# A change to a kernel

A Trainium2 kernel in Tile for eight cores. Each change is traced through the code before it is run; then its result is given, and at the end why.

## The inputs

From the reference program:

~~~python
D_MODEL = 2048
BATCH = 1
SEQ = 1024
DEPTH = 1
N_MIXERS = 2
EPS = 1e-6
CONV_WIDTH = 3
CONV_DIM = D_MODEL
GLA_HEADS = 4
GLA_KEY_DIM = D_MODEL // 2
GLA_VAL_DIM = D_MODEL
GLA_HEAD_K = GLA_KEY_DIM // GLA_HEADS
GLA_HEAD_V = GLA_VAL_DIM // GLA_HEADS
GLA_GATE_RANK = 16
GATE_LOGIT_NORMALIZER = 16.0
GLA_CHUNK = 64
GLA_IN_DIM = 2 * GLA_KEY_DIM + 2 * GLA_VAL_DIM + GLA_GATE_RANK
kernel_name = "hybrid_shortconv_gla_interleaved"
_drawn_inputs = setup_float32
def setup_float32(seed: int = 0) -> dict:
    key = jax.random.key(0)
    ks = jax.random.split(key, 16)
    nrm = lambda k, shape, s: jax.random.normal(k, shape, jnp.float32) * s
    return {
        "x": nrm(ks[0], (BATCH, SEQ, D_MODEL), 1.0),
        "norm0_w": 1.0 + nrm(ks[1], (D_MODEL,), 0.02),
        "conv0_w_in": nrm(ks[2], (D_MODEL, 4 * CONV_DIM), D_MODEL ** -0.5),
        "conv0_w_conv": nrm(ks[3], (CONV_DIM, CONV_WIDTH), CONV_WIDTH ** -0.5),
        "conv0_w_out": nrm(ks[4], (CONV_DIM, D_MODEL), CONV_DIM ** -0.5),
        "norm1_w": 1.0 + nrm(ks[5], (D_MODEL,), 0.02),
        "gla1_w_in": nrm(ks[6], (D_MODEL, GLA_IN_DIM), D_MODEL ** -0.5),
        "gla1_w_gk2": nrm(ks[7], (GLA_GATE_RANK, GLA_KEY_DIM), GLA_GATE_RANK ** -0.5),
        "gla1_b_gk2": nrm(ks[8], (GLA_KEY_DIM,), 0.01),
        "gla1_gn_w": 1.0 + nrm(ks[9], (GLA_HEAD_V,), 0.02),
        "gla1_w_out": nrm(ks[10], (GLA_VAL_DIM, D_MODEL), GLA_VAL_DIM ** -0.5),
        "norm_f_w": 1.0 + nrm(ks[11], (D_MODEL,), 0.02),
    }
def setup_float32(seed=0):
    import zlib
    import numpy as np
    out = dict(_drawn_inputs(seed))
    spreads = {}
    factors = {}
    for name, (base, spread) in spreads.items():
        noise = np.random.default_rng([zlib.crc32(name.encode()), seed]).standard_normal(out[name].shape)
        drawn = base * np.exp(spread * noise) if base else spread * noise
        out[name] = __import__('jax').numpy.asarray(drawn.astype(out[name].dtype))
    for name, factor in factors.items():
        out[name] = (out[name] * factor).astype(out[name].dtype)
    return out
def setup_inputs():
    return {k: jnp.asarray(v).astype(jnp.bfloat16) for k, v in setup_float32(0).items()}
~~~

## The kernel

This version passes the check below.

~~~python
import concourse.bass as bass
from concourse import mybir
from concourse.masks import make_identity
from concourse.libnrt import (
    PhysicalAddress,
    get_dma_mask_from_physical,
    logical_to_physical_core_id,
)
F32 = mybir.dt.float32
BF16 = mybir.dt.bfloat16
ACT = mybir.ActivationFunctionType
ALU = mybir.AluOpType
AX = mybir.AxisListType
ENG = mybir.EngineType
R = 8
T = 1024
D = 2048
P = 128
KT = D // P
HT = 512
LT = HT - 128
CW = D // R
WA = {6: 128, 7: 144}
EPS = 1e-6
RG = [list(range(8))]
ORDER = (1, 2, 3, 0)
K_OUTER = 12
def input_shard_spec():
    eight = ("core_a", "core_b", "hbm")
    return {"conv0_w_out": (None, eight), "conv0_w_conv": (eight, None)}
def kernel(tc, ins, outs):
    nc = tc.nc
    with tc.manual_schedule(engines={ENG.PE, ENG.DVE, ENG.Activation, ENG.Pool, ENG.SP}):
        _body(tc, nc, ins, outs)
def _body(tc, nc, ins, outs):
    x = ins["x"][0]
    w_in = ins["conv0_w_in"]
    w_out = ins["conv0_w_out"]
    w_conv = ins["conv0_w_conv"]
    n0 = ins["norm0_w"]
    nf = ins["norm_f_w"]
    out = outs[0][0]
    pid = nc.gpsimd.partition_id()
    with (
        tc.sbuf_pool(name="big", bufs=1) as big,
        tc.sbuf_pool(name="wk", bufs=2) as wk,
        tc.sbuf_pool(name="wo", bufs=3) as wob,
        tc.sbuf_pool(name="w3", bufs=4) as wo3,
        tc.psum_pool(name="ps", bufs=8) as ps,
    ):
        n0_t = wob.tile([1, D], BF16, name="ob")
        n0_f = big.tile([P, KT], F32, name="n0_f")
        wc_t = big.tile([P, 2, 3], BF16, name="wc_t")
        wc_f = big.tile([P, 2, 3], F32, name="wc_f")
        nf_b = big.tile([P, CW], BF16, name="nf_b")
        xT = [big.tile([P, KT, HT], BF16, name=f"xT{h}") for h in range(2)]
        wt = big.tile([P, KT, 4, CW], BF16, name="wt")
        wo = big.tile([P, KT, CW], BF16, name="wo")
        x_own = big.tile([P, T // P, CW], BF16, name="x_own")
        ones = big.tile([P, P], F32, name="ones")
        ident = big.tile([P, P], BF16, name="ident")
        warm = wk.tile([P, HT], BF16, name="warm")
        diag = big.tile([P, P], F32, name="diag")
        r_own = big.tile([P, P], F32, name="r_own")
        xo = wob.tile([P, D], BF16, name="ob")
        one = big.tile([1, 1], BF16, name="one")
        eps_t = big.tile([P, 1], F32, name="eps_t")
        tiny = big.tile([P, 1], F32, name="tiny")
        mhalf = big.tile([P, 1], F32, name="mhalf")
        PIECES = {"A": (0, HT, (0, 1)), "B0": (HT, HT, (0,)), "B1": (HT, LT, (1,)), "C1": (HT + LT, P, (1,))}
        NT = T // P
        y = {n: big.tile([P, len(c), t], BF16, name=f"y{n}") for n, (_, t, c) in PIECES.items()}
        ya = {n: big.tile([P, R, len(c), t], BF16, name=f"ya{n}") for n, (_, t, c) in PIECES.items()}
        fin = [big.tile([P, R, CW + (2 if t < NT - 2 else 4)], BF16, name=f"fin{t}") for t in range(NT)]
        dat = [f[:, :, 0:CW] if t < NT - 2 else f[:, :, 2 : 2 + CW] for t, f in enumerate(fin)]
        sums = [
            f[:, :, CW : CW + 1] if t < NT - 2 else f[:, :, 1 : CW + 3 : CW + 1] for t, f in enumerate(fin)
        ]
        msg = [f[:, :, 0 : CW + 1] for f in fin[: NT - 2]]
        msg += [fin[t][:, :, 1 : 2 + WA[t]] for t in (6, 7)]
        rest = {t: fin[t][:, :, 2 + WA[t] :] for t in (6, 7)}
        snd = {t: big.tile([P, CW - WA[t] + 2], BF16, name=f"snd{t}") for t in (6, 7)}
        cu = [big.tile([P, 2 + T], F32, name=f"cu{c}") for c in range(2)]
        r_b = big.tile([P, R, P], F32, name="r_b")
        r2_b = big.tile([P, T], F32, name="r2_b")
        r_f = r_b[:].rearrange("p r f -> p (r f)")
        def new():
            return ps.tile([P, HT], F32, name="mm")
        nc.vector.memset(warm[:], 0.0)
        nc.vector.memset(one[:], 1.0)
        nc.vector.memset(eps_t[:], EPS)
        nc.vector.memset(mhalf[:], -0.5)
        nc.vector.memset(ones[:], 1.0)
        for c in range(2):
            nc.vector.memset(cu[c][:, 0:2], 0.0)
        w_g = w_in.rearrange("k (g c) -> k g c", g=4)
        def load_w(eng, p, j):
            eng.dma_start(
                out=wt[:, j, :, :], in_=w_g[j * P : (j + 1) * P, :, bass.ds(p * CW, CW)]
            )
        def load_x(h, k, n):
            nc.sync.dma_start_transpose(
                out=xT[h][:, k : k + n, :], in_=x[h * HT : (h + 1) * HT, k * P : (k + n) * P]
            )
        nc.sync.dma_start(out=n0_t[:], in_=n0[:].unsqueeze(0))
        pid_act = nc.scalar.partition_id()
        for gs in (slice(1, 3), slice(0, 4, 3)):
            nc.scalar.dma_start(
                out=wt[:, 0, gs, :], in_=w_g[0:P, gs, bass.ds(pid_act * CW, CW)]
            )
        load_x(0, 0, 1)
        load_x(0, 1, 1)
        for k in range(2, KT, 2):
            load_x(0, k, 2)
        for q in range(0, KT, 4):
            load_x(1, q, 4)
        load_w(nc.gpsimd, pid, 1)
        make_identity(nc, ident[:])
        for j in range(2, KT):
            load_w(nc.gpsimd, pid, j)
            if j == 7:
                nc.gpsimd.dma_start(out=xo[:], in_=x[bass.ds(pid * P, P), :])
        with nc.allow_non_contiguous_dma(reason="small"):
            nc.gpsimd.dma_start(out=wc_t[:], in_=w_conv.rearrange("(c p) w -> p c w", p=P))
        pw = new()
        def warm_up(n, w=HT):
            for _ in range(n):
                nc.tensor.matmul(pw[:, 0:w], lhsT=warm[:, 0:P], rhs=warm[:, 0:w], start=True, stop=True)
        warm_up(4)
        pn = new()
        for k in range(KT):
            nc.tensor.matmul(
                pn[:, k : k + 1], lhsT=n0_t[:, k * P : (k + 1) * P], rhs=one[:], start=True, stop=True
            )
        warm_up(2)
        warm_up(1, 2 * P)
        nc.vector.tensor_copy(n0_f[:], pn[:, 0:KT])
        def scale_w(j):
            nc.vector.tensor_scalar(
                out=wt[:, j, :, :], in0=wt[:, j, :, :], scalar1=n0_f[:, j : j + 1],
                scalar2=None, op0=ALU.mult,
            )
        def own_rstd():
            sq = [wk.tile([P, 1], F32, name=n) for n in ("s1", "s2")]
            s3 = wk.tile([P, 1], F32, name="s3")
            for i in range(2):
                junk = wk.tile([P, HT], F32, name="zr")
                nc.scalar.activation(
                    junk[:].bitcast(BF16), xo[:, i * (D // 2) : (i + 1) * (D // 2)], ACT.Square,
                    accum_out=sq[i][:],
                )
            return sq, s3
        def mm_in(pt, g, c, t0, tn, ks):
            h, o = t0 // HT, t0 % HT
            for k in ks:
                nc.tensor.matmul(
                    pt[:, 0:tn], lhsT=wt[:, k, g, c * P : (c + 1) * P], rhs=xT[h][:, k, o : o + tn],
                    start=(k == 0), stop=(k == KT - 1),
                )
        class Mix:
            def __init__(self, c, t0, tn, dst):
                self.c, self.t0, self.tn, self.dst = c, t0, tn, dst
                self.rs, self.r2s = r_f[:, t0 : t0 + tn], r2_b[:, t0 : t0 + tn]
            def tmp(self, n):
                return wk.tile([P, HT], F32, name=n)[:, 0 : self.tn]
            def cc(self, p):
                self.cr = self.tmp("cr")
                nc.vector.tensor_tensor(self.cr, p[:, 0 : self.tn], self.r2s, op=ALU.mult)
            def u(self, p):
                v0, self.v1 = self.tmp("v0"), self.tmp("v1")
                c, tn, o = self.c, self.tn, 2 + self.t0
                v1 = self.v1
                nc.vector.tensor_tensor(cu[c][:, o : o + tn], p[:, 0:tn], self.cr, op=ALU.mult)
                nc.scalar.activation(v0, cu[c][:, o - 2 : o - 2 + tn], ACT.Copy, scale=wc_f[:, c, 0:1])
                self.beside_act()
                nc.vector.scalar_tensor_tensor(
                    v1, cu[c][:, o - 1 : o - 1 + tn], wc_f[:, c, 1:2], v0, op0=ALU.mult, op1=ALU.add
                )
                nc.vector.scalar_tensor_tensor(
                    v1, cu[c][:, o : o + tn], wc_f[:, c, 2:3], v1, op0=ALU.mult, op1=ALU.add
                )
                nc.vector.tensor_tensor(v1, v1, self.rs, op=ALU.mult)
            def z(self, p):
                zr = self.tmp("zr")
                nc.vector.tensor_tensor(zr, p[:, 0 : self.tn], self.rs, op=ALU.mult)
                nc.scalar.activation(zr, zr, ACT.Silu)
                nc.vector.tensor_tensor(self.v1, zr, self.v1, op=ALU.mult)
            def beside_act(self):
                pass
            def b(self, p):
                for d, lo, n in self.dst:
                    nc.vector.tensor_tensor(
                        d, p[:, lo : lo + n], self.v1[:, lo : lo + n], op=ALU.mult
                    )
            def step(self, g, p):
                (self.b, self.cc, self.u, self.z)[g](p)
            def gates(self, gs):
                for g in gs:
                    p = new()
                    mm_in(p, g, self.c, self.t0, self.tn, range(KT))
                    self.step(g, p)
        def lhs_y(tt, k):
            r, c = k // 2, k % 2
            if tt < 4:
                return ya["A"][:, r, c, tt * P : (tt + 1) * P]
            if c and tt == 7:
                return ya["C1"][:, r, 0, :]
            return ya["B1" if c else "B0"][:, r, 0, (tt - 4) * P : (tt - 3) * P]
        def mm_out(po, tt, ks, first, last, lo=0, n=CW):
            for i, k in enumerate(ks):
                nc.tensor.matmul(
                    po[:, 0:n], lhsT=lhs_y(tt, k), rhs=wo[:, k, lo : lo + n],
                    start=(first and i == 0), stop=(last and i == len(ks) - 1),
                )
        def pre_norm(po, tt, d, q, lo, w, added):
            if added:
                rs = po[:, 0:w]
            else:
                rs = wk.tile([P, CW], F32, name="rs")[:]
                nc.vector.tensor_tensor(rs, po[:, 0:w], x_own[:, tt, :], op=ALU.add)
            junk = wk.tile([P, CW], BF16, name="junk")
            with nc.allow_low_precision(reason="one rounding of the finished partial sum"):
                nc.scalar.activation(junk[:, 0:w], rs, ACT.Square, accum_out=q)
            nc.vector.tensor_tensor(d, rs, nf_b[:, lo : lo + w], op=ALU.mult)
        def rank0(*engines):
            for arm in tc.SwitchCoreId(engines, 128):
                if arm.logical % R == 0:
                    yield
        def stat(n):
            return wk.tile([P, 1], F32, name=n)[:]
        def scale_store(tt, ob, s3, cuts):
            o_v = out[tt * P : (tt + 1) * P, :].rearrange("p (r c) -> p r c", r=R)
            for lo, hi in zip(cuts, cuts[1:]):
                h = slice(lo, hi)
                nc.vector.tensor_scalar(ob[:, h, :], dat[tt][:, h, :], s3, None, op0=ALU.mult)
                nc.sync.dma_start(out=o_v[:, h, :], in_=ob[:, h, :])
        def rstd_early(tt):
            t = wo3.tile([P, R], F32, name="tree")
            s3 = wo3.tile([P, 1], F32, name="s3p")[:]
            v = sums[tt].rearrange("p r o -> p (r o)")
            for _ in rank0(ENG.Pool):
                nc.gpsimd.tensor_tensor(t[:, 0:4], v[:, 0:4], v[:, 4:8], op=ALU.add)
                nc.gpsimd.tensor_tensor(t[:, 4:6], t[:, 0:2], t[:, 2:4], op=ALU.add)
                nc.gpsimd.tensor_tensor(t[:, 6:7], t[:, 4:5], t[:, 5:6], op=ALU.add)
                nc.gpsimd.tensor_scalar(t[:, 7:8], t[:, 6:7], 1.0 / D, EPS, op0=ALU.mult, op1=ALU.add)
                nc.gpsimd.tensor_tensor(s3, t[:, 7:8], mhalf[:], op=ALU.pow)
            return s3
        def out_buf():
            return wob.tile([P, R, CW], BF16, name="ob")
        def finish_early(tt, ob, s3, cuts=(0, R)):
            for _ in rank0(ENG.DVE, ENG.SP):
                scale_store(tt, ob, s3, cuts)
        def finish_late(tt):
            sq, rs, ob = stat(f"sq{tt}"), stat(f"rs{tt}"), out_buf()
            for _ in rank0(ENG.DVE, ENG.Activation, ENG.SP):
                if tt == 6:
                    nc.vector.tensor_copy(rest[tt][:, 0, :], snd[tt][:])
                nc.vector.tensor_reduce(sq, sums[tt], axis=AX.XY, op=ALU.add)
                nc.scalar.activation(rs, sq, ACT.Abs_reciprocal_sqrt, scale=1.0 / D, bias=eps_t[:])
                scale_store(tt, ob, rs, (0, 2, 4, R))
        for gs in (slice(1, 3), slice(0, 4, 3)):
            nc.vector.tensor_scalar(
                out=wt[:, 0, gs, :], in0=wt[:, 0, gs, :], scalar1=n0_f[:, 0:1], scalar2=None, op0=ALU.mult
            )
        for k in range(1, 9):
            scale_w(k)
        sq, s3 = own_rstd()
        nc.vector.tensor_scalar(s3[:], sq[0][:], sq[1][:], 1.0 / D, op0=ALU.add, op1=ALU.mult)
        nc.vector.tensor_scalar(s3[:], s3[:], EPS, None, op0=ALU.add)
        nc.gpsimd.tensor_tensor(s3[:], s3[:], mhalf[:], op=ALU.pow)
        nc.vector.tensor_scalar(diag[:], ident[:], s3[:], None, op0=ALU.mult)
        for k in range(9, KT):
            scale_w(k)
        nc.vector.tensor_copy(wc_f[:], wc_t[:])
        pt = {(g, c): new() for g in ORDER for c in range(2) if (g, c) != (0, 1)}
        for k in range(K_OUTER):
            for (g, c), t in pt.items():
                mm_in(t, g, c, 0, HT, [k])
            if k == 9:
                pr = new()
                nc.tensor.matmul(pr[:, 0:P], lhsT=ones[:], rhs=diag[:], start=True, stop=True)
                nc.scalar.activation(r_own[:], pr[:, 0:P], ACT.Copy)
                with tc.collective(replica_groups=RG, shared_outs=[r_b[:]], sems=1) as cc:
                    inc = cc.remote_dma_broadcast_einops(
                        r_b[:], r_own[:], remote_sem=cc.sems[0], repeat="R p f -> S p R f"
                    )
                    cc.wait_inc(cc.sems[0], inc, acquire=[r_b[:]])
                for h in range(2):
                    s = slice(h * HT, (h + 1) * HT)
                    nc.scalar.activation(r2_b[:, s], r_f[:, s], ACT.Square)
        for t in snd.values():
            nc.gpsimd.memset(t[:], 0.0)
        nc.gpsimd.dma_start(out=wo[:], in_=w_out.rearrange("(k p) c -> p k c", p=P))
        nc.gpsimd.dma_start(
            out=x_own[:], in_=x[:, bass.ds(pid * CW, CW)].rearrange("(t p) c -> p t c", p=P)
        )
        nc.gpsimd.dma_start(
            out=nf_b[:], in_=nf[bass.ds(pid * CW, CW)].unsqueeze(0).to_broadcast([P, CW])
        )
        with tc.collective(
            replica_groups=RG,
            shared_outs=[t[:] for t in ya.values()] + [t[:] for t in fin],
            sems=len(PIECES) + NT + 4,
        ) as cc:
            sem_y = dict(zip(PIECES, cc.sems))
            sem_f = cc.sems[len(PIECES) : -4]
            sem_r = dict(zip((6, 7), cc.sems[-4:-2]))
            sem_l = dict(zip((6, 7), cc.sems[-2:]))
            def gather_y(*names):
                inc = [
                    cc.remote_dma_broadcast_einops(
                        ya[n][:], y[n][:], remote_sem=sem_y[n], repeat="R p c t -> S p R c t"
                    )
                    for n in names
                ]
                for n, i in zip(names, inc):
                    cc.wait_inc(sem_y[n], i, acquire=[ya[n][:]])
            def arms():
                for arm in tc.SwitchCoreId([ENG.Pool]):
                    me = arm.logical % R
                    phys = [
                        logical_to_physical_core_id(arm.logical - me + q, arm.node_id_4, trn_type="TRN2")
                        for q in range(R)
                    ]
                    masks = [get_dma_mask_from_physical(q, phys[0]) for q in phys]
                    yield me, PhysicalAddress.from_phys(phys[0]), masks
            def send(tt, me, pa, masks):
                if me:
                    cc.remote_dma(
                        msg[tt][:, me, :], msg[tt][:, 0, :], remote_sem=sem_f[tt],
                        pid=pa.pnc, routing_id=pa.rid, dma_engine_mask=masks[me],
                    )
            def receive(tt, me, pa, masks):
                if me == 0:
                    cc.wait_inc(
                        sem_f[tt], sum(m.bit_count() for m in masks[1:]),
                        acquire=[msg[tt][:, 1:R, :]],
                    )
            def gather_f(tt):
                for where in arms():
                    send(tt, *where)
                    receive(tt, *where)
            def out_tile(tt):
                po = new()
                mm_out(po, tt, range(KT), True, True)
                pre_norm(po, tt, dat[tt][:, 0, :], sums[tt][:, 0, :], 0, CW, False)
            for g, c in sorted(pt, key=lambda gc: gc[1]):
                mm_in(pt[g, c], g, c, 0, HT, range(K_OUTER, KT))
            m = Mix(0, 0, HT, [(y["A"][:, 0, :], 0, HT)])
            for g in ORDER:
                m.step(g, pt[g, 0])
            m = Mix(1, 0, HT, [(y["A"][:, 1, :], 0, HT)])
            for g in ORDER[:3]:
                m.step(g, pt[g, 1])
            m.gates([0])
            gather_y("A")
            m = Mix(0, HT, HT, [(y["B0"][:, 0, :], 0, HT)])
            m.gates(ORDER)
            gather_y("B0")
            m = Mix(1, HT, LT, [(y["B1"][:, 0, :], 0, LT)])
            m.gates(ORDER)
            gather_y("B1")
            s3 = {}
            for tt in range(6):
                out_tile(tt)
                gather_f(tt)
                s3[tt] = rstd_early(tt)
                if tt >= 2:
                    finish_early(tt - 2, out_buf(), s3[tt - 2])
            m = Mix(1, HT + LT, P, [(y["C1"][:, 0, :], 0, P)])
            ob4 = out_buf()
            m.beside_act = lambda: finish_early(4, ob4, s3[4], (0, 4))
            m.gates(ORDER[:3])
            nc.scalar.activation(tiny[:], eps_t[:], ACT.Abs_reciprocal_sqrt)
            m.gates(ORDER[3:])
            gather_y("C1")
            finish_early(4, ob4, s3[4], (4, R))
            finish_early(5, out_buf(), s3[5])
            def last_even(tt, lo, n):
                po = new()
                nc.tensor.matmul(
                    po[:, 0:n], lhsT=ident[:], rhs=x_own[:, tt, lo : lo + n], start=True, stop=False
                )
                mm_out(po, tt, range(0, KT, 2), False, False, lo, n)
                return po
            def last_part(tt, lo, w):
                po = last_even(tt, lo, w)
                mm_out(po, tt, range(1, KT, 2), False, True, lo, w)
                return po
            def norm_a(tt):
                w = WA[tt]
                pre_norm(last_part(tt, 0, w), tt, dat[tt][:, 0, 0:w], sums[tt][:, 0, 0:1], 0, w, True)
            def norm_b(po, tt, dst):
                w = WA[tt]
                v = CW - w
                pre_norm(po, tt, dst[:, 0:v], dst[:, v : v + 1], w, v, True)
            norm_a(6)
            norm_b(last_part(6, WA[6], CW - WA[6]), 6, snd[6][:])
            norm_a(7)
            p7 = last_part(7, WA[7], CW - WA[7])
            for arm in tc.SwitchCoreId((ENG.DVE, ENG.Activation), 128):
                if arm.logical % R:
                    norm_b(p7, 7, snd[7][:])
            for where in arms():
                if where[0]:
                    for tt in (6, 7):
                        send(tt, *where)
                        inc = cc.remote_dma_broadcast_einops(
                            rest[tt], snd[tt][:], remote_sem=sem_r[tt],
                            repeat="R p f -> S p R f", local_sem=sem_l[tt],
                        )
            inc = inc * (R - 1) // R
            for tt in (6, 7):
                for where in arms():
                    receive(tt, *where)
                cc.wait_inc(sem_r[tt], inc, acquire=[rest[tt][:, 1:R, :]])
            finish_late(6)
            for _ in rank0(ENG.DVE, ENG.Activation):
                norm_b(p7, 7, rest[7][:, 0, :])
            finish_late(7)
            for where in arms():
                if where[0]:
                    for tt in (6, 7):
                        cc.wait_inc(
                            sem_l[tt], nc.gpsimd.remote_dma_broadcast_local_sem_inc,
                            acquire_for_writing=[snd[tt][:]], block_collective=True,
                        )
~~~

## The check

Each version is built for the chip and then run in the instruction-level simulator with its race detector on. The run must end, and the outputs must be finite and agree with the reference within bounds. A version can fail by a data race, a semaphore race, a deadlock, NaN or inf, wrong values, a read of memory that it has not written, or a refusal by the build. The simulator fills memory that was never written with NaN and refuses most reads of bytes that still belong to an earlier tile. Tile gives a tile its slot at its first write; tiles of one tag take their slots in the order in which the code first writes them, while other ready work may be reordered; a deadlock over slots is found when the kernel is built.

## Change 1, to the kernel above

~~~diff
--- before.py
+++ after.py
@@ -20,7 +20,7 @@
 HT = 512
 LT = HT - 128
 CW = D // R
-WA = {6: 128, 7: 144}
+CUTS = {6: (0, 128, CW), 7: (0, 112, 192, CW)}
 EPS = 1e-6
 RG = [list(range(8))]
 ORDER = (1, 2, 3, 0)
@@ -71,15 +71,18 @@
         NT = T // P
         y = {n: big.tile([P, len(c), t], BF16, name=f"y{n}") for n, (_, t, c) in PIECES.items()}
         ya = {n: big.tile([P, R, len(c), t], BF16, name=f"ya{n}") for n, (_, t, c) in PIECES.items()}
-        fin = [big.tile([P, R, CW + (2 if t < NT - 2 else 4)], BF16, name=f"fin{t}") for t in range(NT)]
-        dat = [f[:, :, 0:CW] if t < NT - 2 else f[:, :, 2 : 2 + CW] for t, f in enumerate(fin)]
-        sums = [
-            f[:, :, CW : CW + 1] if t < NT - 2 else f[:, :, 1 : CW + 3 : CW + 1] for t, f in enumerate(fin)
-        ]
-        msg = [f[:, :, 0 : CW + 1] for f in fin[: NT - 2]]
-        msg += [fin[t][:, :, 1 : 2 + WA[t]] for t in (6, 7)]
-        rest = {t: fin[t][:, :, 2 + WA[t] :] for t in (6, 7)}
-        snd = {t: big.tile([P, CW - WA[t] + 2], BF16, name=f"snd{t}") for t in (6, 7)}
+        nsum = [1 if t < 6 else 2 * ((len(CUTS[t]) - 1 + 1) // 2) for t in range(NT)]
+        fin = [big.tile([P, R, CW + n + n % 2], BF16, name=f"fin{t}") for t, n in enumerate(nsum)]
+        dat = [f[:, :, 0:CW] for f in fin]
+        sums = [f[:, :, CW : CW + n] for f, n in zip(fin, nsum)]
+        msg = [f[:, :, 0 : CW + 1] if t < 6 else f[:, :, 0 : CUTS[t][1]] for t, f in enumerate(fin)]
+        rest, snd = {}, {}
+        for t, cuts in CUTS.items():
+            for i, lo in enumerate(cuts[1:-1], 1):
+                hi = cuts[i + 1] if i + 2 < len(cuts) else CW + nsum[t]
+                rest[t, i] = fin[t][:, :, lo:hi]
+                snd[t, i] = big.tile([P, hi - lo], BF16, name=f"snd{t}{i}")
+        last = {t: max(i for u, i in snd if u == t) for t in CUTS}
         cu = [big.tile([P, 2 + T], F32, name=f"cu{c}") for c in range(2)]
         r_b = big.tile([P, R, P], F32, name="r_b")
         r2_b = big.tile([P, T], F32, name="r2_b")
@@ -228,12 +231,12 @@
                     yield
         def stat(n):
             return wk.tile([P, 1], F32, name=n)[:]
-        def scale_store(tt, ob, s3, cuts):
+        def scale_store(tt, ob, s3, cuts, engines=(nc.sync,)):
             o_v = out[tt * P : (tt + 1) * P, :].rearrange("p (r c) -> p r c", r=R)
-            for lo, hi in zip(cuts, cuts[1:]):
+            for i, (lo, hi) in enumerate(zip(cuts, cuts[1:])):
                 h = slice(lo, hi)
                 nc.vector.tensor_scalar(ob[:, h, :], dat[tt][:, h, :], s3, None, op0=ALU.mult)
-                nc.sync.dma_start(out=o_v[:, h, :], in_=ob[:, h, :])
+                engines[i % len(engines)].dma_start(out=o_v[:, h, :], in_=ob[:, h, :])
         def rstd_early(tt):
             t = wo3.tile([P, R], F32, name="tree")
             s3 = wo3.tile([P, 1], F32, name="s3p")[:]
@@ -250,14 +253,22 @@
         def finish_early(tt, ob, s3, cuts=(0, R)):
             for _ in rank0(ENG.DVE, ENG.SP):
                 scale_store(tt, ob, s3, cuts)
-        def finish_late(tt):
-            sq, rs, ob = stat(f"sq{tt}"), stat(f"rs{tt}"), out_buf()
-            for _ in rank0(ENG.DVE, ENG.Activation, ENG.SP):
-                if tt == 6:
-                    nc.vector.tensor_copy(rest[tt][:, 0, :], snd[tt][:])
+        def finish_late(own):
+            st = {tt: (stat(f"sq{tt}"), stat(f"rs{tt}"), out_buf()) for tt in (6, 7)}
+            def rstd(tt):
+                sq, rs, _ = st[tt]
                 nc.vector.tensor_reduce(sq, sums[tt], axis=AX.XY, op=ALU.add)
                 nc.scalar.activation(rs, sq, ACT.Abs_reciprocal_sqrt, scale=1.0 / D, bias=eps_t[:])
-                scale_store(tt, ob, rs, (0, 2, 4, R))
+            def store(tt, cuts, engines=(nc.sync,)):
+                scale_store(tt, st[tt][2], st[tt][1], cuts, engines)
+            for _ in rank0(ENG.DVE, ENG.Activation, ENG.SP):
+                own(1)
+                rstd(6)
+                store(6, (0, 2))
+                own(2)
+                store(6, (2, 4, R))
+                rstd(7)
+                store(7, (0, 2, 4, R), (nc.sync, nc.scalar))
         for gs in (slice(1, 3), slice(0, 4, 3)):
             nc.vector.tensor_scalar(
                 out=wt[:, 0, gs, :], in0=wt[:, 0, gs, :], scalar1=n0_f[:, 0:1], scalar2=None, op0=ALU.mult
@@ -300,12 +311,12 @@
         with tc.collective(
             replica_groups=RG,
             shared_outs=[t[:] for t in ya.values()] + [t[:] for t in fin],
-            sems=len(PIECES) + NT + 4,
+            sems=len(PIECES) + NT + 2 * len(snd),
         ) as cc:
             sem_y = dict(zip(PIECES, cc.sems))
-            sem_f = cc.sems[len(PIECES) : -4]
-            sem_r = dict(zip((6, 7), cc.sems[-4:-2]))
-            sem_l = dict(zip((6, 7), cc.sems[-2:]))
+            sem_f = cc.sems[len(PIECES) :][:NT]
+            sem_r = dict(zip(snd, cc.sems[len(PIECES) + NT :]))
+            sem_l = dict(zip(snd, cc.sems[len(PIECES) + NT + len(snd) :]))
             def gather_y(*names):
                 inc = [
                     cc.remote_dma_broadcast_einops(
@@ -383,45 +394,56 @@
                 )
                 mm_out(po, tt, range(0, KT, 2), False, False, lo, n)
                 return po
-            def last_part(tt, lo, w):
-                po = last_even(tt, lo, w)
-                mm_out(po, tt, range(1, KT, 2), False, True, lo, w)
+            def even(tt, i):
+                lo, hi = CUTS[tt][i : i + 2]
+                return last_even(tt, lo, hi - lo)
+            def odd(po, tt, i):
+                lo, hi = CUTS[tt][i : i + 2]
+                mm_out(po, tt, range(1, KT, 2), False, True, lo, hi - lo)
                 return po
-            def norm_a(tt):
-                w = WA[tt]
-                pre_norm(last_part(tt, 0, w), tt, dat[tt][:, 0, 0:w], sums[tt][:, 0, 0:1], 0, w, True)
-            def norm_b(po, tt, dst):
-                w = WA[tt]
-                v = CW - w
-                pre_norm(po, tt, dst[:, 0:v], dst[:, v : v + 1], w, v, True)
-            norm_a(6)
-            norm_b(last_part(6, WA[6], CW - WA[6]), 6, snd[6][:])
-            norm_a(7)
-            p7 = last_part(7, WA[7], CW - WA[7])
+            def norm(po, tt, i, dst, q):
+                lo, hi = CUTS[tt][i : i + 2]
+                pre_norm(po, tt, dst[:, 0 : hi - lo], q[:, i : i + 1], lo, hi - lo, True)
+            def sum_sent(tt):
+                t = snd[tt, last[tt]]
+                return t[:, CW - CUTS[tt][-2] :]
+            norm(odd(even(6, 0), 6, 0), 6, 0, dat[6][:, 0, :], sum_sent(6))
+            norm(odd(even(6, 1), 6, 1), 6, 1, snd[6, 1], sum_sent(6))
+            nc.vector.tensor_copy(rest[6, 1][:, 0, :], snd[6, 1][:])
+            norm(odd(even(7, 0), 7, 0), 7, 0, dat[7][:, 0, :], sum_sent(7))
+            p7 = {i: odd(even(7, i), 7, i) for i in (1, 2)}
             for arm in tc.SwitchCoreId((ENG.DVE, ENG.Activation), 128):
                 if arm.logical % R:
-                    norm_b(p7, 7, snd[7][:])
+                    for i, po in p7.items():
+                        norm(po, 7, i, snd[7, i], sum_sent(7))
             for where in arms():
                 if where[0]:
-                    for tt in (6, 7):
-                        send(tt, *where)
+                    sent = -1
+                    for (tt, i), t in snd.items():
+                        if tt != sent:
+                            send(tt, *where)
+                            sent = tt
                         inc = cc.remote_dma_broadcast_einops(
-                            rest[tt], snd[tt][:], remote_sem=sem_r[tt],
-                            repeat="R p f -> S p R f", local_sem=sem_l[tt],
+                            rest[tt, i], t[:], remote_sem=sem_r[tt, i],
+                            repeat="R p f -> S p R f", local_sem=sem_l[tt, i],
                         )
             inc = inc * (R - 1) // R
             for tt in (6, 7):
                 for where in arms():
                     receive(tt, *where)
-                cc.wait_inc(sem_r[tt], inc, acquire=[rest[tt][:, 1:R, :]])
-            finish_late(6)
-            for _ in rank0(ENG.DVE, ENG.Activation):
-                norm_b(p7, 7, rest[7][:, 0, :])
-            finish_late(7)
+                for u, i in snd:
+                    if u == tt:
+                        cc.wait_inc(sem_r[u, i], inc, acquire=[rest[u, i][:, 1:R, :]])
+            def own(i):
+                lo, hi = CUTS[7][i : i + 2]
+                if i == 1:
+                    nc.vector.tensor_copy(sums[7][:, 0, 0:1], sum_sent(7)[:, 0:1])
+                norm(p7[i], 7, i, dat[7][:, 0, lo:hi], sums[7][:, 0, :])
+            finish_late(own)
             for where in arms():
                 if where[0]:
-                    for tt in (6, 7):
+                    for q, t in snd.items():
                         cc.wait_inc(
-                            sem_l[tt], nc.gpsimd.remote_dma_broadcast_local_sem_inc,
-                            acquire_for_writing=[snd[tt][:]], block_collective=True,
+                            sem_l[q], nc.gpsimd.remote_dma_broadcast_local_sem_inc,
+                            acquire_for_writing=[t[:]], block_collective=True,
                         )
~~~

### Trace

1. Hunks in the diff's order.
- `WA` becomes `CUTS`: tile 6 is cut at 128, tile 7 at 112 and 192.
- `fin`, `dat`, `sums`, `msg`, `rest` and `snd` are laid out again; `nsum` and `last` are new.
- `scale_store` takes a list of DMA engines.
- `finish_late(own)` handles tiles 6 and 7 inside one rank-0 arm.
- The semaphore count becomes `len(PIECES) + NT + 2 * len(snd)`, with new slices.
- The tail has `even`, `odd`, `norm`, `sum_sent`, `p7` as a dict, a send loop over `snd`, waits per (tt, i) and `own`.

2. Layout with numbers. `nsum` is 1 for t < 6. For t = 6, `len(CUTS[6])` is 3, so 2 * (3 // 2) = 2. For t = 7 the length is 4, so 2 * (4 // 2) = 4. The `fin` widths are 256 + 1 + 1 = 258 for t < 6, 258 for t = 6, and 260 for t = 7. `sums[6]` is columns 256:258 and `sums[7]` is columns 256:260. Tile 7 has three parts, so three partial sums and one pad column, 259.

3. Pieces.
- `rest[6, 1]` is 128:258, so `snd[6, 1]` is 130 wide.
- `rest[7, 1]` is 112:192, 80 wide.
- `rest[7, 2]` is 192:260, 68 wide.
- `msg[6]` is 0:128 and `msg[7]` is 0:112.
- Together these cover each row with no overlap.

The `snd` total is 278 elements, against 130 + 114 = 244 before, while `fin6` shrinks by 2 per rank. Growth is a few dozen bytes, so no space sum is needed.

4. Semaphores. 4 + 8 + 2 * 3 = 18. `sem_f` takes indices 4 to 11. `sem_r` zips the three keys with 12 to 14, since zip stops at the shorter side, and `sem_l` takes 15 to 17. All are distinct. Each of the seven non-zero ranks raises `sem_r[q]` once, and `inc * (R - 1) // R` scales the broadcast count for seven senders. The code reuses one `inc` for all three pieces. Before, it served widths 130 and 114 in the same way; the body of the broadcast is not printed, so nothing rests on it.

5. Sends and their sources. For tile 6, `norm(..., 6, 0, dat[6][:, 0, :], sum_sent(6))` puts its sum in `snd[6, 1]` column 128. Part 1 puts data in 0:128 and its sum in 129. Is everything sent written? Yes: 128 data columns and 2 sums. For tile 7, `sum_sent(7)` is `snd[7, 2][:, 64:68]`. Part 0 writes column 64 on every rank. The non-zero arm writes 65 and 66 and the data. Column 67 is never written by a `norm`, but `for t in snd.values(): nc.gpsimd.memset(t[:], 0.0)` still runs over all three tiles, so the sent pad is zero. That closes the sending side.

6. Sending ranks and buffer reuse. The loop sends `msg[6]`, then (6, 1), then `msg[7]`, (7, 1) and (7, 2). `sent` changes only at a new tt, so each `msg` goes once. Each piece is held by its own `sem_l[q]` wait at the end. The new `tensor_copy(rest[6, 1][:, 0, :], snd[6, 1][:])` reads a tile that the broadcast only reads, and writes row 0, while arrivals go to rows 1 to 7. No two writers meet there.

7. PSUM and slots. The tail opens one `mm` bank for each of two parts of 6 and three of 7, with two held in `p7`; eight slots exist. The widths of 128, 112, 80 and 64 fp32 columns fit one 2 KiB bank. The even group opens with `start=True` on the identity matmul and `odd` ends with `stop=True`. Two `ob` tiles in `finish_late` are first written in tile order, 6 then 7, with three slots. DMA from `nc.scalar` is in an arm that includes `ENG.Activation`, and ACT may issue such copies.

8. Rank 0's row of tile 6. `rstd(6)` reduces `sums[6]`, columns 256 and 257 of rows 0 to 7. Row 0 gets both from the `tensor_copy` of all 130 columns. Rows 1 to 7 get both from the broadcasts, acquired by `rest[u, i][:, 1:R, :]`. Every byte has a writer.

9. Rank 0's row of tile 7. `rstd(7)` runs `nc.vector.tensor_reduce(sq, sums[7], axis=AX.XY, op=ALU.add)`, which reads columns 256, 257, 258 and 259 of rows 0 to 7. Rows 1 to 7 arrive in full through `rest[7, 2]`, 192:260, with the zero pad. For row 0, who writes each column?
- 256: `own(1)` copies `sum_sent(7)[:, 0:1]` into `sums[7][:, 0, 0:1]`.
- 257: `norm(p7[1], 7, 1, ..., sums[7][:, 0, :])` writes `q[:, 1:2]`.
- 258: `own(2)` writes `q[:, 2:3]`.
- 259: no line in `own` names it.

10. Could another line reach row 0, column 259 of `fin7` on rank 0? The memset covers `snd` only. The early tiles' `out_tile` writes `dat[tt]` and `sums[tt]` for tt 0 to 5. `send` with `if me:` moves `msg[7]`, columns 0:112, into row `me`. The broadcasts are traced under `if where[0]`, so rank 0 never sends and no core fills row 0; the wait acquires rows 1 to 7 only. The full-row copy exists for `rest[6, 1]` and not for `rest[7, 2]`. `fin7` comes from `big` with bufs=1 under its own name, and nothing memsets it. The column therefore stays unwritten.

11. Did the earlier version read this column? It took `sums` as `f[:, :, 1 : CW + 3 : CW + 1]`, columns 1 and 258, and skipped 259. The new contiguous slice of four brings the pad into the reduce, so the exposure is new.

12. Consequence. On rank 0, the output core, the reduce takes 128 partitions × one never-written element each. That memory is filled with NaN, so `sq`, then `rs`, then every row of tile 7's output would be NaN if the read is let through. The read happens on every schedule, since no writer exists to be ordered with it.

13. Weighing. Layout, semaphores, PSUM and sends close. The one finding is certain: row 0, column 259 is read by `rstd(7)` with no writer. The first event is the read of unwritten memory; NaN in the output is its sequel. The forecast is a failure as a read of memory never written, with NaN as the second name for the same fault.

Verdict before the run: it reads memory that it has not written, or goes out of bounds (chance of passing: 4 in 100).

### Result

The version read memory that it had not written, or went out of bounds.

~~~text
concourse.bass_interp.WorkerFailure: Worker process crashed during simulation: 1 (exit code 1)
Worker 1 raised RuntimeError: Attempt to read data for sbuf tensor fin7_148 (id: 41) accessed memory that's partially uninitialized
~~~

## Trying a fix

Steps 9 and 10 found this fault: tensor `fin7_148` is `fin7`, whose row 0, column 259 no line writes before `rstd(7)` reduces four columns. `own(1)` should copy all four of `sum_sent(7)`, whose last is the memset zero; `norm` then overwrites 257 and 258.

~~~diff
--- before.py
+++ after.py
@@ -438,5 +438,5 @@
                 lo, hi = CUTS[7][i : i + 2]
                 if i == 1:
-                    nc.vector.tensor_copy(sums[7][:, 0, 0:1], sum_sent(7)[:, 0:1])
+                    nc.vector.tensor_copy(sums[7][:, 0, :], sum_sent(7))
                 norm(p7[i], 7, i, dat[7][:, 0, lo:hi], sums[7][:, 0, :])
             finish_late(own)
~~~

Rank 0's row 0 then holds the first sum, two later sums and a zero pad, so the reduce reads written bytes only. The source is zeroed in `snd` on every rank, and the copy precedes both `norm` writes in code order. No tile, slot or semaphore is added. What remains is a second fault hidden behind the first, in the three broadcasts or the stores of the merged rank-0 arm. Chance of passing: 89 in 100.

The patched version passed the check.

The pass confirms that the wider copy gives every byte `rstd(7)` reduces a writer, and that no second fault stood behind it in the simulator; it was not run on a chip. The patch cures the fault. It gives up no part of the change, but orders the two later sum writes of row 0 after the copy. Tile 6 has two sums and no pad, so it needs no such mend.

## Why change 1 failed

The deciding rule comes from the check: no read of bytes that nothing has written. It is broken on every schedule, because a missing writer cannot be supplied by waiting.

What protected these lines in the original kernel was the strided pick `1 : CW + 3 : CW + 1`, which took columns 1 and 258 and skipped the pad.

A chip would be harmed: by the code, whatever bytes lay in 259 enter tile 7's sum of squares and its scale (not run).

The trace in hindsight. Steps 9 and 10 decided it, and they hold. Recounted, 130 + 80 + 68 = 278, 4 + 8 + 6 = 18 and the widths 258, 258 and 260 hold, as do the old columns 1 and 258 in step 11. Step 4 left the broadcast's body open; the patched version, whose semaphore lines are unchanged, passed, which settles that for the simulator. The NaN of step 12 is a sequel that no run showed: the simulator refused the read first.

To carry over. When a change widens what an instruction reads, as where a strided pick of sums becomes a contiguous slice with a pad, check that every column it now reads, the pad included, has a writer in every row it reads, the core's own row included, and not only in the rows that arrive from peers.
